# A change to a kernel

A Trainium2 kernel in raw Bass. Each change is traced through the code before it is run; then its result is given, and at the end why.

## The inputs

From the reference program:

~~~python
D_MODEL = 1024
BATCH = 1
SEQ = 256
DEPTH = 1
RWKV_HEADS = 8
RWKV_HD = 64
RWKV_W = RWKV_HEADS * RWKV_HD
DECAY_LORA = 64
ICLR_LORA = 64
VRES_LORA = 32
GATE_LORA = 128
LNX_EPS = 64e-5
SB_HEADS = 8
SB_HD = 64
SB_W = SB_HEADS * SB_HD
SB_BLOCK = 128
MEM_LEN = 256
MEM_HEADS = 4
MEM_HD = 128
MEM_W = MEM_HEADS * MEM_HD
N_BRANCH = 3
BRANCH_W = 512
D_FF = 2816
CONV_W = 3
NORM_EPS = 1e-6
RWKV_SPLITS = (RWKV_W, RWKV_W, RWKV_W, DECAY_LORA, ICLR_LORA, GATE_LORA)
RWKV_COLS = sum(RWKV_SPLITS)
IN_COLS = RWKV_COLS + 3 * SB_W + MEM_W + N_BRANCH * D_MODEL
D_MIX = D_MODEL
ATTN_HEADS = 8
ATTN_HD = 64
ATTN_W = ATTN_HEADS * ATTN_HD
MOBA_BLOCK = 256
MOBA_TOPK = 3
Q_BLOCK = 128
REC_HEADS = 4
REC_DK = 128
REC_DV = 128
REC_W = REC_HEADS * REC_DK
REC_VW = REC_HEADS * REC_DV
REC_CHUNK = 64
PEER_HEADS = 8
PEER_NKEYS = 128
PEER_N = PEER_NKEYS * PEER_NKEYS
PEER_DKEY = 256
PEER_TOPK = 16
PEER_TOKEN_BLOCK = 128
IN_COLS_2 = sum(IN_WIDTHS)
_drawn_inputs = setup_inputs
def setup_inputs(seed=0):
    out = dict(first_inputs(seed))
    for name, value in second_inputs(seed + 1).items():
        if name != "x":
            out[name + "_2"] = value
    return out
def setup_inputs(seed=0):
    import zlib
    import numpy as np
    out = dict(_drawn_inputs(seed))
    spreads = {}
    factors = {'decay_w2': 6.478,
     'iclr_a0': 4.214,
     'k_k': 29.915,
     'k_a': 2.948,
     'lnx_g': 13.854,
     'lnx_b': 30.951,
     'sb_q_norm_g': 18.298,
     'sb_k_norm_g': 15.928,
     'mem_norm_g': 8.0,
     'mem_q_norm_g': 8.0,
     'mem_k_norm_g': 8.0,
     'conv_b': 11.8,
     'rec_lb_logits_2': 3.026,
     'rec_norm_g_2': 46.088,
     'norm2_g_2': 47.09,
     'norm2_g': 4.732,
     'norm1_g_2': 2.788}
    for name, (base, spread) in spreads.items():
        noise = np.random.default_rng([zlib.crc32(name.encode()), seed]).standard_normal(out[name].shape)
        drawn = base * np.exp(spread * noise) if base else spread * noise
        out[name] = __import__('jax').numpy.asarray(drawn.astype(out[name].dtype))
    for name, factor in factors.items():
        out[name] = (out[name] * factor).astype(out[name].dtype)
    return out
~~~

## The kernel

This version passes the check below. Parts that the changes do not touch are left out, as marked.

~~~python
import numpy as np
import concourse.bass as bass
from concourse import mybir
F32 = mybir.dt.float32
U32 = mybir.dt.uint32
F32R = mybir.dt.float32r
ALU = mybir.AluOpType
ACT = mybir.ActivationFunctionType
AX = mybir.AxisListType
P = 128
T = 256
D = 1024
KT = D // P
# ... lines 14 to 22 left out
SLOTS = 4
# ... lines 24 to 92 left out
    for tt in range(2):
# ... lines 94 to 108 left out
def build(nc, A):
    sems = {}
    def S(name):
        if name not in sems:
            sems[name] = nc.semaphore(name).__enter__()
        return sems[name]
# ... lines 115 to 125 left out
    bank = [nc.psum_tensor(f"bank{i}", [P, 512], F32).__enter__() for i in range(8)]
# ... lines 127 to 211 left out
    normf, y_junk = late[:, N_LATE - SLOTS, :], ring[:, 1, :]
# ... lines 213 to 228 left out
    hf_in, hq_in, qk_in, hg_in = pj[:, 0:4, :], pj[:, 4:8, :], pj[:, 8:16, :], pj[:, 16:20, :]
    tok2 = at3(5120, 8, 2, P)
    cat = at3(7168, 8, T)
    hw = 13312
    hq, hk, hcum = (at3(hw + 1024 * i, 4, T) for i in range(3))
    hE, hX = ([at3(hw + 3072 + 2048 * n + 1024 * i, 4, T) for i in range(2)] for n in range(2))
    hf = hX[1]
    hacc = at3(hw + 7168, 2, 4, P)
    hx = at3(hw + 8192, 4, P)
    hnear, hmul = at3(hw + 8704, 8, NEAR), at3(hw + 8960, 8, NEAR)
    hrow = at3(hw + 9216, P)
    mbz, mbp, mbt = ([at3(23056 + 768 * n + 384 * i, 3 * P) for i in range(2)] for n in range(3))
    mbm, mbs, mbr = ([at3(25360 + 4 * n + 2 * i, 2) for i in range(2)] for n in range(3))
    lbv = at3(26656, 16)
    norm_at += [(at3(20992, KT, T), at3(26140, T), at3(26396, T)), (at3(20992, KT, T), at3(23040, T), at3(23296, T)),
                (at3(20992, KT, T), at3(23040, T), at3(23296, T))]
    rtok = at3(28680, 4)
    subk = at3(0, N_WQ, NK)
    qp = at3(2048, 4, T)
    scores = [at3(3072, 4, 2, NK), at3(4096, PH, 2, NK)]
    htok = at3(6144, 2, D)
    work, cand = at3(8192, T), at3(8448, T)
    top_v, top_f = at3(8704, 2, TOPK), at3(8736, 2, TOPK)
    top_i = at3(8768, 2, TOPK).bitcast(U32)
    sel_v, pos_u = at3(8800, TOPK), at3(8816, TOPK).bitcast(U32)
    place_u, place_f = at3(8832, 2, TOPK).bitcast(U32), at3(8864, 2, TOPK)
    key_f = at3(8896, 2 * TOPK)
    eqm = at3(8928, 2, TOPK, TOPK)
    soft = at3(9440, 2 * PH, TOPK)
    rsum, rinv = at3(9696, 2 * PH), at3(9712, 1)
    UVS = 8
    e_act, e_gelu = at3(9720, UVS), at3(9728, UVS)
    gate_p = at3(9736, 2, P)
    eidx = at3(9992, 2, P).bitcast(U32)
    uv = [at3(10248 + 2 * D * i, 2 * D) for i in range(UVS)]
    ss, rs = at3(26632, 2, 2), at3(26640, 2)
    diag = at3(27656, UVS, P)
    def bank_free(eng, tile):
        if tile >= SLOTS:
            sem, i = OWNER[tile - SLOTS]
            eng.wait_ge(S(sem), i + 1)
    def bank_of(stage, i):
        return bank[(TILE0[stage] + i) % SLOTS]
    def done(eng, ins, sem, n):
        ins.then_inc(S(sem), 1)
        eng.wait_ge(S(sem), n)
    def chain(eng, name):
        n = [0]
        def step(ins):
            n[0] += 1
            done(eng, ins, name, n[0])
        return step, n
    block = nc.Block().__enter__()
    @block.sync
    def _(sp):
        def load(slot, page, n):
            sp.dma_start(ring[:, slot, :], page).then_inc(S(f"page_in{slot}"), 16)
        for half in range(2):
            r = slice(4 * half, 4 * half + 4)
            sp.dma_start(x[:, r, :], A["xT"][:, r, :]).then_inc(S(f"x_in{half}"), 16)
            load(half, A["pages"][half], 1)
        for s in range(2, SLOTS):
            load(s, A["pages"][s], 1)
        def load_late(i):
            sp.dma_start(late[:, LATE_SLOT[i], :], A["pages"][LATE0 + i]).then_inc(S("late_in"), 16)
        for page in range(SLOTS, LATE0 - 1):
            if page - SLOTS in NTH and page - SLOTS not in EARLY:
                sp.wait_ge(S("lo_ready"), NTH[page - SLOTS])
            else:
                sp.wait_ge(S("page_done"), page - SLOTS + 1)
            load(page % SLOTS, A["pages"][page], 1)
            if PAGE0["out2"] <= page < PAGE0["out2"] + SLOTS:
                load_late(page - PAGE0["out2"])
        for page in range(PAGE0["wq"] - SLOTS, PAGE0["wq"]):
            sp.wait_ge(S("page_done"), page + 1)
            load_late(SLOTS + page % SLOTS)
            if page % SLOTS < SLOTS - 1:
                load_late(2 * SLOTS + page % SLOTS)
            else:
                sp.dma_start(normf, A["normf"]).then_inc(S("normf_in"), 16)
# ... lines 309 to 315 stand in the diff
    @block.tensor
    def _(pe):
        mm = nc.tensor.matmul
        def page_ready(page):
            if page in NTH:
                pe.wait_ge(S("lo_ready"), NTH[page])
            elif page >= LATE0:
                pe.wait_ge(S("late_in"), 16 * N_LATE)
            else:
                pe.wait_ge(S(f"page_in{page % SLOTS}"), 16 * (page // SLOTS + 1))
        def products(page, hi, lo):
            slot = page % SLOTS
            if page not in NTH:
                return [(ring[:, slot, :], hn if page in WHOLE else hi)]
            if page in EARLY:
                high, low = early_hi[(page - EARLY[0]) % SLOTS], ring_lo[:, slot, :]
                return [(high, hi), (high, lo), (low, hi)]
            return [(w_hi[:, slot, :], hi), (w_hi[:, slot, :], lo), (w_lo[:, slot, :], hi)]
        def linear(stage, hi, lo=None, by_token=False, part=None, ready=None, between=None):
            first, n = part or (0, TILES[stage])
            for b in range(first, first + n):
                page = PAGE0[stage] + b
                page_ready(page)
                bank_free(pe, TILE0[stage] + b)
                out, ways = bank_of(stage, b), products(page, hi, lo)
                for tt in range(2 if by_token else 1):
                    for k in range(KT):
                        if ready and b == 0:
                            pe.wait_ge(S(ready[0]), ready[1] + k + 1)
                        for n_, (w, y) in enumerate(ways):
                            w, y = w[:, k * P:(k + 1) * P], y[:, k, :]
                            flags = dict(start=k == 0 and n_ == 0, stop=k == KT - 1 and n_ == len(ways) - 1)
                            if by_token:
                                last = mm(out[:, tt * P:(tt + 1) * P], y[:, tt * P:(tt + 1) * P], w, **flags)
                            else:
                                last = mm(out[:, 0:T], w, y, **flags)
                        if between:
                            between(k)
                last.then_inc(S("page_done"), 1)
        def first_pages(n, stage, hi, lo, ready, late_from):
            for k0, k1 in ((0, late_from), (late_from, KT)):
                for b in range(n):
                    page = PAGE0[stage] + b
                    if k0 == 0:
                        page_ready(page)
                        bank_free(pe, TILE0[stage] + b)
                    ways = products(page, hi, lo)
                    for k in range(k0, k1):
                        if b == 0:
                            pe.wait_ge(S(ready[0]), ready[1] + k + 1)
                        for n_, (w, y) in enumerate(ways):
                            last = mm(bank_of(stage, b)[:, 0:T], w[:, k * P:(k + 1) * P], y[:, k, :], start=k == 0 and n_ == 0,
                                      stop=k == KT - 1 and n_ == len(ways) - 1)
                    if k1 == KT:
                        last.then_inc(S("page_done"), 1)
        def down():
            for j in range(KT):
                bank_free(pe, TILE0["down"] + j)
                out = bank_of("down", j)
                for k in range(FT):
                    n = FT * j + k
                    page, at = PAGE0["down"] + n // 8, n % 8
                    if at == 0:
                        page_ready(page)
                    if j == 0:
                        pe.wait_ge(S("ff_split"), k + 1)
                    for n_, (w, y) in enumerate(products(page, ff_hi, ff_lo)):
                        last = mm(out[:, 0:T], w[:, at * P:(at + 1) * P], y[:, k, :], start=k == 0 and n_ == 0,
                                  stop=k == FT - 1 and n_ == 2)
                    if at == 7:
                        last.then_inc(S("page_done"), 1)
        def branch(stage, n, first=0, last_b=4):
            for b in range(first, last_b):
                page = PAGE0[stage] + b
                page_ready(page)
                for t in range(2):
                    bank_free(pe, TILE0[stage] + 2 * b + t)
                    for k in range(4):
                        if n:
                            ways = products(page, y_hi[:, 4 * n - 4:4 * n, :], y_lo[:, 4 * n - 4:4 * n, :])
# ... lines 396 to 514 left out
        for tt in range(2):
# ... lines 516 to 883 left out
        for tt in range(2):
# ... lines 885 to 890 left out
        for tt in range(2):
# ... lines 892 to 902 left out
        for tt in range(2):
            for k in range(KT):
                mm(bank[2 * tt + k // 4][:, (k % 4) * P:(k % 4 + 1) * P], x[:, k, tt * P:(tt + 1) * P], ident, start=k % 4 == 0, stop=False)
        def add(tt, slot, i, stop):
            pe.wait_ge(S("diag_ready"), i)
            for j in range(2):
                last = mm(bank[2 * tt + j][:, :], diag[:, slot, :], uv[slot][:, D + j * 512:D + (j + 1) * 512], start=False, stop=stop)
                if tt and stop and j == 0:
                    last.then_inc(S("half_done"), 1)
            last.then_inc(S("row_used"), 1)
# ... lines 913 to 926 left out
    def _(act):
        step, _ = chain(act, "act_step")
        A_ = nc.scalar.activation
# ... lines 930 to 933 left out
        def norm_tile(i, stage, k, gain):
            if stage == "out":
# ... lines 936 to 941 left out
                A_(x_hi[:, k, :], new, ACT.Identity, scale=V(gain, k)).then_inc(S("x_hi"), 1)
                return
            act.wait_ge(S(stage + "_out"), k + 1)
            if i < 4:
                A_(x_hi[:, k, :], x[:, k, :], ACT.Identity, scale=V(gain, k)).then_inc(S("x_hi"), 1)
            if i >= 3:
                last = A_(hn[:, k, :], x[:, k, :], ACT.Identity, scale=V(gain, k))
# ... lines 949 to 1000 left out
        A_(tmp2, cc, ACT.Exp, scale=-1.0).then_inc(S("b_act"), 1)
# ... lines 1002 to 1006 left out
        for tt in range(2):
# ... lines 1008 to 1013 left out
        for q in range(2):
            last = A_(Mn[:, q::2, :], two(bank[4 + q][:, 0:T], NEAR), ACT.Copy, scale=-1.0)
# ... lines 1016 to 1051 left out
        def g_copy(c):
            act.wait_ge(S("b_pe"), B_PE[f"g{c}"])
            gp = Gs.rearrange("p (f o i) -> p f o i", o=2, i=64)
            A_(gp[:, :, 0, :], two(bank[4][:, 0:T], 64), ACT.Copy, scale=-1.0)
            A_(gp[:, :, 1, :], two(bank[5][:, 0:T], 64), ACT.Copy, scale=-1.0).then_inc(S("b_act"), 1)
# ... lines 1057 to 1099 left out
        def z_copy(half):
# ... lines 1101 to 1103 left out
            for h in range(4 * half, 4 * half + 4):
                A_(sbz[:, h, 0:T], bank[4 + h % 4][:, 0:T], ACT.Copy, scale=col[:, h:h + 1])
                last = A_(sbz[:, h, T:zc], bank[4 + h % 4][:, T:zc], ACT.Copy, scale=col[:, 8 + h:9 + h])
# ... lines 1107 to 1182 left out
        def up_centre(b):
# ... lines 1184 to 1186 left out
            A_(up_u[:, b % UU, :], up_h[b % HU], ACT.Identity, bias=V("conv_b", b), scale=V("conv_w2", b))\
# ... lines 1188 to 1226 left out
        def take_tokens(stage, i, first):
            tt = i % 2
            act.wait_ge(S("page_done"), PAGE0[stage] + i + 2 - tt)
            A_(tok2[:, first + i - tt:first + i - tt + 2, tt, :], two(bank_of(stage, i)[:, 0:2 * P], P), ACT.Copy, scale=rtok[:, tt:tt + 1])\
                .then_inc(S(stage + "_out"), 1)
        def h_exp(lv):
# ... lines 1233 to 1236 left out
            A_(e[:, :, 0:half], e[:, :, 0:half], ACT.Exp, scale=-1.0).then_inc(S("h_exp"), 1)
        def mb_exp(h):
# ... lines 1239 to 1241 left out
            for tt in range(2):
                r = slice(P * tt, P * (2 * tt + 1))
                last = A_(mbp[h % 2][:, r], mbz[h % 2][:, r], ACT.Exp, bias=mbm[h % 2][:, tt:tt + 1], scale=2.0 ** (-8.0 * (h + 1) / BH),
# ... lines 1245 to 1324 left out
            act.wait_ge(S("cat_rec"), h + 1)
            cat_high(4 + h)
        for j in range(KT):
            high_ahead(PAGE0["out2"] + j)
            if j:
                norm_tile(4, "out2", j - 1, "norm2_g_2")
        norm_tile(4, "out2", KT - 1, "norm2_g_2")
        high_ahead(PAGE0["wq"])
        def take_wq(b):
            act.wait_ge(S("page_done"), PAGE0["wq"] + b + 1)
            if b >= 4:
                act.wait_ge(S("score_up"), (b - 4) // 2 + 1)
            A_(qp[:, b % 4, :], bank[4 + b % 2][:, 0:T], ACT.Copy).then_inc(S("wq_out"), 1)
        def take_score(h):
            act.wait_ge(S("score_up"), h + 1)
            if h >= 4:
                act.wait_ge(S("rows_ready"), h - 3)
            for tt in range(2):
                A_(scores[tt][:, h if tt else h % 4, :, :], two(bank[6 + tt][:, 0:2 * NK], NK), ACT.Copy)\
                    .then_inc(S("score_taken"), 1)
        def soft_exp(j):
            act.wait_ge(S("soft_in"), j + 1)
            A_(soft[:, j, :], soft[:, j, :], ACT.Exp, accum_out=rsum[:, j:j + 1]).then_inc(S("soft_exp"), 1)
        def gelu(n):
            s, tt, m = n % UVS, n // P, n % P
            act.wait_ge(S("dot_ready"), n + 1)
            A_(e_gelu[:, s:s + 1], e_act[:, s:s + 1], ACT.Gelu).then_inc(S("gelu_ready"), 1)
            if m % TOPK == 0:
                act.wait_ge(S("gates_ready"), n // TOPK + 1)
            act.wait_ge(S("gelu_ready"), n + 1)
            A_(e_act[:, s:s + 1], e_gelu[:, s:s + 1], ACT.Copy, scale=gate_p[:, tt, m:m + 1]).then_inc(S("weight_ready"), 1)
            act.wait_ge(S("weight_ready"), n + 1)
            A_(diag[:, s, :], ident, ACT.Copy, scale=e_act[:, s:s + 1]).then_inc(S("diag_ready"), 1)
        for b in range(2):
            act.wait_ge(S("first_up"), b + 1)
            A_(qp[:, b, 0:P], bank[4 + b][:, 0:P], ACT.Copy).then_inc(S("first_in"), 1)
        act.wait_ge(S("first_score"), 1)
        A_(scores[0][:, 0, :, :], two(bank[6][:, 0:2 * NK], NK), ACT.Copy).then_inc(S("score_taken"), 1)
        act.wait_ge(S("norm_mean"), 5)
        A_(rtok[:, 2:4], rtok[:, 2:4], ACT.Sqrt).then_inc(S("norm_root"), 1)
        act.wait_ge(S("norm_inv"), 5)
        act.wait_ge(S("htok_up"), 1)
        for tt in range(2):
            for j in range(2):
                last = A_(htok[:, tt, j * 512:(j + 1) * 512], bank[2 * tt + j][:, :], ACT.Copy, scale=rtok[:, 2 + tt:3 + tt])
        last.then_inc(S("htok_in"), 1)
        for b in range(2):
            act.wait_ge(S("page_done"), PAGE0["wq"] + b + 1)
            A_(qp[:, b, P:T], bank[4 + b][:, P:T], ACT.Copy).then_inc(S("wq_out"), 1)
        soft_exp(0)
        A_(at3(9714, 1), ident[:, 0:1], ACT.Gelu)
        take_wq(2)
        act.wait_ge(S("score_up"), 1)
        A_(scores[1][:, 0, :, :], two(bank[7][:, 0:2 * NK], NK), ACT.Copy).then_inc(S("score_taken"), 1)
        take_wq(3)
        take_score(1)
        def y_square(tt, j):
            if tt and j == 0:
                act.wait_ge(S("half_done"), 1)
            else:
                act.wait_ge(S("row_used"), P * (tt + 1))
            A_(y_junk[:, j * 512:(j + 1) * 512], bank[2 * tt + j][:, :], ACT.Square, accum_out=ss[:, tt, j:j + 1])\
                .then_inc(S("y_sq"), 1)
        def y_root(tt):
            act.wait_ge(S("y_mean"), tt + 1)
            A_(rs[:, tt:tt + 1], rs[:, tt:tt + 1], ACT.Sqrt, scale=1.0 / D).then_inc(S("y_root"), 1)
        for j in range(2 * PH):
            for r in range(TOPK):
                gelu(j * TOPK + r)
                if j == PH and r in (4, 8):
                    y_square(0, r // 4 - 1)
                if j == PH + 1 and r == 4:
                    y_root(0)
                if j < 6 and r in (3, 6):
                    take_wq(2 * j + 4 + r // 6)
                if j < 6 and r == 8:
                    take_score(j + 2)
                if j + 1 < 2 * PH and r == (4 if j else 6):
                    soft_exp(j + 1)
        A_(e_gelu[:, 0:1], ident[:, 0:1], ACT.Sqrt)
# ... lines 1405 to 1410 stand in the diff
        v = nc.vector
        tt_ = v.tensor_tensor
        stt = v.scalar_tensor_tensor
        ts = v.tensor_scalar
        def norm_mean(i):
            dve.wait_ge(S("norm_sum"), i + 1)
            ts(norm_at[i][1], bank[4][:, 0:T], 1.0 / D, 1e-6, ALU.mult, ALU.add).then_inc(S("norm_mean"), 1)
        def norm_inv(i):
            dve.wait_ge(S("norm_root"), i + 1)
            done(dve, v.reciprocal(norm_at[i][2], norm_at[i][1]), "norm_inv", i + 1)
        def norm_apply(i, src, gain, dst, out_sem="norm_out"):
            for k in range(KT):
                last = stt(dst[:, k, :], src[:, k, :], V(gain, k), norm_at[i][2], ALU.mult, ALU.mult)
            last.then_inc(S(out_sem), 1)
        def norm_low(i, k, gain):
            dve.wait_ge(S("x_hi"), KT * (i - 2) + k + 1)
            stt(x_lo[:, k, :], x[:, k, :], V(gain, k), x_hi[:, k, :].bitcast(F32), ALU.mult, ALU.subtract)\
                .then_inc(S("x_split"), 1)
        def take(stage, i, b, dst):
            dve.wait_ge(S("page_done"), PAGE0[stage] + b + 1)
            tt_(dst[:, b, :], bank_of(stage, b)[:, 0:T], norm_at[i][2], ALU.mult).then_inc(S(stage + "_out"), 1)
        dve.wait_ge(S("vec_in"), 16)
        for k in range(KT):
            if k % 4 == 0:
                dve.wait_ge(S(f"x_in{k // 4}"), 16)
            ts(xg[:, k, :], x[:, k, :], V("norm1_g", k), None, ALU.mult).then_inc(S("xg_ready"), 1)
        def evict(b, shift=False):
            i = A_ORDER[b]
            dve.wait_ge(S("page_done"), PAGE0["in_a"] + b + 1)
            tt_(proj[:, i, :], bank_of("in_a", b)[:, 0:T], norm_at[0][2], ALU.mult).then_inc(S("in_a_out"), 1)
            if shift:
                d = shd[:, b % 4, :]
                dve.wait_ge(S("in_a_out"), b + 1)
                tt_(d[:, 1:T], proj[:, i, 0:T - 1], proj[:, i, 1:T], ALU.subtract)
                step(ts(d[:, 0:1], proj[:, i, 0:1], -1.0, None, ALU.mult))
                return stt(proj[:, i, :], d, V("mu", i), proj[:, i, :], ALU.mult, ALU.add)
        def level(lv):
            return many(cst(C_NEAR + NEAR * lv, NEAR), ITEMS)
        def near_cross(lv):
            dve.wait_ge(S("b_pe"), B_PE[f"pp{lv - 1}"])
            tt_(Cn, Mn, level(lv + 2), ALU.mult)
        def near_add(lv):
            dve.wait_ge(S("b_pe"), B_PE[f"dd{lv}"])
            dve.wait_ge(S("b_pe"), B_PE[f"dt{lv}"])
            tt_(DDn, DDn, two(bank[7][:, :], NEAR), ALU.add)
            tt_(DTn, DTn, two(bank[6][:, :], NEAR), ALU.add).then_inc(S("b_dve"), 1)
        def pairs_read(j):
            side, G = j // 4, j % 4
            dve.wait_ge(S("b_pe"), B_PE[f"pairs{j}"])
            for q in range(2):
                pb = bank[4 + q][:, :].rearrange("p (h s t) -> p h s t", h=2, s=2)
                hs = slice(4 * G + q, 4 * G + 4, 2)
                if side == 0:
                    ts(MT[:, hs, :], pb[:, :, 0, :], -1.0, None, ALU.mult)
                    last = tt_(RB[:, hs, :], pb[:, :, 1, :], incl, ALU.mult)
                else:
                    tt_(KA[:, hs, :], pb[:, :, 0, :], strict, ALU.mult)
                    last = tt_(RK[:, hs, :], pb[:, :, 1, :], incl, ALU.mult)
            last.then_inc(S("b_dve"), 1)
        strict, incl = many(cst(C_STRICT), 2), many(cst(C_INCL), 2)
        strict4 = many(cst(C_STRICT), 4)
        c4 = lambda t_: t_.rearrange("p a (c t) -> p a c t", t=P)
        sbq, sbk, mq = proj[:, 14:18, :], proj[:, 18:22, :], proj[:, 22:26, :]
        norm_mean(0)
        norm_inv(0)
        evict(0, True)
        evict(1, True).then_inc(S("b_dve"), 1)
        for b in range(2, 6):
            last = evict(b, True)
        step(last)
        for ft in range(4):
            last = ts(kk[:, ft, :], raw_k[:, ft, :], V("k_k", ft), None, ALU.mult)
        step(last)
        tt_(tmp2, kk, kk, ALU.mult).then_inc(S("b_dve"), 1)
        v.memset(DT, 0.0)
        dve.wait_ge(S("b_act"), B_ACT["lora_taken"])
        for ft in range(4):
            last = ts(tmp1[:, ft, :], iclr[:, ft, :], -1.0, V("k_a", ft), ALU.add, ALU.mult)
        step(last)
        stt(raw_k, tmp1, 1.0, raw_k, ALU.add, ALU.mult)
        evict(6, True)
        step(ts(logw, logw, DECAY_SCALE, None, ALU.mult))
# ... lines 1493 to 1498 left out
        ts(row[0:8, :], bank[6][0:8, 0:T], 1e-24, None, ALU.max).then_inc(S("b_dve"), 1)
# ... lines 1500 to 1509 left out
        v.reciprocal(row[0:8, :], row[0:8, :]).then_inc(S("b_dve"), 1)
# ... lines 1511 to 1552 left out
        done(dve, last, "b_dve", B_DVE["near_read"])
# ... lines 1554 to 1604 left out
        ts(row[0:12, :], bank[6][0:12, 0:T], cst(C_MEAN, 1)[0:12, :], 1e-6, ALU.mult, ALU.add)
        ts(col[:, 0:16], bank[7][:, 0:16], SHD * 1e-6, None, ALU.add)
        ts(col[:, 16:24], bank[7][:, 16:24], MHD * 1e-6, None, ALU.add).then_inc(S("b_dve"), 1)
        dve.wait_ge(S("b_pe"), B_PE["gn_var"])
        ts(row2[0:8, :], bank[4][0:8, 0:T], 1.0 / RHD, 64e-5, ALU.mult, ALU.add).then_inc(S("b_dve"), 1)
        dve.wait_ge(S("b_act"), B_ACT["qk_root"])
        v.reciprocal(row[0:12, :], row[0:12, :])
        v.reciprocal(col[:, 0:24], col[:, 0:24]).then_inc(S("b_dve"), 1)
        dve.wait_ge(S("b_act"), B_ACT["gn_root"])
        v.reciprocal(row2[0:8, :], row2[0:8, :]).then_inc(S("b_dve"), 1)
# ... lines 1615 to 1624 left out
        done(dve, last, "b_dve", B_DVE["mk"])
# ... lines 1626 to 1638 left out
        def logit(half):
# ... lines 1640 to 1644 left out
            ts(sbz[:, r, :], sbz[:, r, :], 0.0, None, ALU.min).then_inc(S("b_dve"), 1)
# ... lines 1646 to 1688 left out
        for h in range(MH):
            dve.wait_ge(S("b_pe"), B_PE["score"])
            for tt in range(2):
                last = ts(att_z[h][:, tt, :], bank[4 + h][:, tt * T:(tt + 1) * T], col[:, 16 + 4 * tt + h:17 + 4 * tt + h], None, ALU.mult)
            step(last)
            step(v.reduce_max(att_m[:, h, :], att_z[h], AX.X))
            ts(att_m[:, h, :], att_m[:, h, :], -1.0, None, ALU.mult).then_inc(S("b_dve"), 1)
        for h in range(MH):
            dve.wait_ge(S("b_act"), B_ACT[f"mexp{h}"])
            step(v.reciprocal(att_r[:, h, :], att_s[:, h, :]))
# ... lines 1699 to 1819 left out
        def mb_logits(h):
# ... lines 1821 to 1827 left out
            ts(m, m, -slope, None, ALU.mult).then_inc(S("att_z"), 1)
        def mb_share(h):
            p_, r_ = mbp[h % 2], mbr[h % 2]
            dve.wait_ge(S("att_e"), h + 1)
            step(v.reciprocal(r_, mbs[h % 2]))
            ts(p_[:, 0:P], p_[:, 0:P], r_[:, 0:1], None, ALU.mult)
            ts(p_[:, P:3 * P], p_[:, P:3 * P], r_[:, 1:2], None, ALU.mult).then_inc(S("att_p"), 1)
# ... lines 1835 to 1841 left out
        step(ts(lbv[:, 8:12], lbv[:, 4:8], -1.0, 1.0, ALU.mult, ALU.add))
        for h in range(GH):
            last = ts(hf[:, h, :], hE[0][:, h, :], lbv[:, 8 + h:9 + h], lbv[:, 4 + h:5 + h], ALU.mult, ALU.add)
        done(dve, last, "h_dve", H_DVE["f"])
        take("in2", 3, 4, pj)
        ts(hk, hf, -1.0, 1.0, ALU.mult, ALU.add).then_inc(S("h_dve"), 1)
# ... lines 1848 to 1858 left out
        for u in range(UNITS):
# ... lines 1860 to 1898 left out
            if u == 13:
                dve.wait_ge(S("h_pe"), H_PE["hn_sum"])
                ts(hrow[0:8, :], bank[4][0:8, 0:P], 1.0 / P, 1e-6, ALU.mult, ALU.add).then_inc(S("h_dve"), 1)
                cat_low(3)
                dve.wait_ge(S("h_act"), H_ACT["hn_root"])
                v.reciprocal(hrow[0:8, :], hrow[0:8, :]).then_inc(S("h_dve"), 1)
# ... lines 1905 to 1923 left out
        def resolve(tt, h, a, b, bits=4):
            r, n = slice(a, b), 1 << bits
            ts(place_u[:, 0, r], pos_u[:, r], bits, None, ALU.logical_shift_right)
            step(ts(place_u[:, 1, r], pos_u[:, r], n - 1, None, ALU.bitwise_and))
# ... lines 1928 to 1948 left out
        def rank(j):
            tt, h = j // PH, j % PH
            sc = [scores[tt][:, h if tt else h % 4, i, :] for i in range(2)]
            wk = [work[:, i * NK:(i + 1) * NK] for i in range(2)]
            dve.wait_ge(S("score_taken"), 2 * h + tt + 1)
            for i in range(2):
                last = v.max(top_v[:, i, 0:8], sc[i])
            at = mark(last)
            yield
            dve.wait_ge(S("dve_step"), at)
            for i in range(2):
                last = v.max_index(top_i[:, i, 0:8], top_v[:, i, 0:8], sc[i])
            if j == 0:
                step(last)
                stt(eidx[:, 0, 0:1], top_i[:, 0, 0:1], 7, top_i[:, 1, 0:1], ALU.logical_shift_left, ALU.bitwise_or).then_inc(S("row0_ready"), 1)
                step(tt_(two(cand[:, 0:64], 8), each(top_v[:, 0, 0:8], 8), many(top_v[:, 1, 0:8], 8), ALU.add))
                v.tensor_copy(top_f[:, :, 0:8], top_i[:, :, 0:8])
                step(v.max(sel_v[:, 0:8], cand[:, 0:64]))
                step(v.max_index(pos_u[:, 0:8], sel_v[:, 0:8], cand[:, 0:64]))
                for _ in resolve(0, 0, 0, 8, 3):
                    pass
                dve.wait_ge(S("rows_half"), 1)
            for i in range(2):
                last = v.match_replace(wk[i], top_v[:, i, 0:8], sc[i], -BIG)
            at = mark(last)
            yield
            dve.wait_ge(S("dve_step"), at)
            for i in range(2):
                last = v.max(top_v[:, i, 8:16], wk[i])
            step(last)
            for i in range(2):
                v.max_index(top_i[:, i, 8:16], top_v[:, i, 8:16], wk[i])
            at = mark(tt_(two(cand, TOPK), each(top_v[:, 0, :], TOPK), many(top_v[:, 1, :], TOPK), ALU.add))
            yield
            dve.wait_ge(S("dve_step"), at)
            v.tensor_copy(top_f, top_i)
            step(v.max(sel_v[:, 0:8], cand))
            v.max_index(pos_u[:, 0:8], sel_v[:, 0:8], cand)
            yield
            step(v.match_replace(work, sel_v[:, 0:8], cand, -BIG))
            at = mark(v.max(sel_v[:, 8:16], work))
            yield
            dve.wait_ge(S("dve_step"), at)
            step(v.max_index(pos_u[:, 8:16], sel_v[:, 8:16], work))
            ts(soft[:, j, :], sel_v, sel_v[:, 0:1], rtok[:, 2 + tt:3 + tt], ALU.subtract, ALU.mult).then_inc(S("soft_in"), 1)
            yield
            yield from resolve(tt, h, 0 if j else TOPK // 2, TOPK)
            dve.wait_ge(S("rows_ready"), j + 1)
            yield
        def experts(j):
            tt, h = j // PH, j % PH
            dve.wait_ge(S("soft_exp"), j + 1)
            step(v.reciprocal(rinv, rsum[:, j:j + 1]))
            ts(gate_p[:, tt, h * TOPK:(h + 1) * TOPK], soft[:, j, :], rinv, None, ALU.mult).then_inc(S("gates_ready"), 1)
            for r in range(TOPK):
                n, s = j * TOPK + r, r % UVS
                dve.wait_ge(S(f"row_in{s}"), 16 * (n // UVS + 1))
                stt(uv[s][:, 0:D], uv[s][:, 0:D], 1.0, htok[:, tt, :], ALU.mult, ALU.mult, accum_out=e_act[:, s:s + 1])\
                    .then_inc(S("dot_ready"), 1)
                if j == 0 and r < PARTS // 2:
                    next(ranks[1])
                    next(ranks[1])
                elif j and r < PARTS - EARLY and j + 1 < 2 * PH:
                    next(ranks[j + 1])
                elif r >= TOPK - EARLY and j + 2 < 2 * PH:
                    next(ranks[j + 2])
        PARTS, EARLY = 10, 4
        ranks = [rank(j) for j in range(2 * PH)]
        first = ranks[0]
        next(first)
        dve.wait_ge(S("norm_sum"), 5)
        ts(rtok[:, 2:4], bank[0][:, 0:2], 1.0 / D, 1e-6, ALU.mult, ALU.add).then_inc(S("norm_mean"), 1)
        next(first)
        dve.wait_ge(S("norm_root"), 5)
        done(dve, v.reciprocal(rtok[:, 2:4], rtok[:, 2:4]), "norm_inv", 5)
        for _ in first:
            pass
        dve.wait_ge(S("htok_in"), 1)
        def y_mean(tt):
            dve.wait_ge(S("y_sq"), 2 * tt + 2)
# ... lines 2029 to 2038 stand in the diff
            experts(j)
            if j == PH:
# ... lines 2041 to 2046 stand in the diff
    def _(pool):
        def low(n):
            slot = SPLIT[n] % SLOTS
            pool.wait_ge(S("hi_ready"), n + 1)
            if SPLIT[n] in EARLY:
                high = early_hi[(SPLIT[n] - EARLY[0]) % SLOTS].bitcast(F32)
                nc.gpsimd.tensor_tensor(ring_lo[:, slot, :], ring[:, slot, :], high, ALU.subtract).then_inc(S("lo_ready"), 1)
                return
            nc.gpsimd.tensor_tensor(w_lo[:, slot, :], ring[:, slot, :], w_hi[:, slot, :].bitcast(F32), ALU.subtract)\
                .then_inc(S("lo_ready"), 1)
        def gather(n):
            slot, tt, m = n % UVS, n // P, n % P
            if n == 0:
                pool.wait_ge(S("row0_ready"), 1)
            elif n == 1:
                pool.wait_ge(S("rows_half"), 1)
            elif n == 5:
                pool.wait_ge(S("norm_sum"), 5)
            elif n == TOPK // 2:
                pool.wait_ge(S("rows_ready"), 1)
            elif n % TOPK == 0:
                pool.wait_ge(S("rows_ready"), n // TOPK + 1)
            if n >= UVS:
                pool.wait_ge(S("row_used"), n - UVS + 1)
            nc.gpsimd.indirect_dma_start(out=uv[slot], out_offset=None, in_=A["experts"],
                                         in_offset=bass.IndirectOffsetOnAxis(ap=eidx[:, tt, m:m + 1], axis=0))\
                .then_inc(S(f"row_in{slot}"), 16)
        for i in range(2):
            a = norm_at[i][0]
            pool.wait_ge(S("sq"), KT * (i + 1))
            if i:
                pool.wait_ge(S("b_dve"), B_DVE["kk_sq"])
            for j, n in enumerate((4, 2, 1)):
                nc.gpsimd.tensor_tensor(a[:, 0:n, :], a[:, 0:n, :], a[:, n:2 * n, :], ALU.add).then_inc(S("sq_tree"), 1)
                pool.wait_ge(S("sq_tree"), 3 * i + j + 1)
        for n in range(len(SPLIT)):
            low(n)
        for g in range(2 * P):
            gather(g)
    block.__exit__(None, None, None)
def kernel(**inputs):
    import concourse.bacc as _bacc
    from concourse.bass_utils import run_bass_kernel_spmd as _run
    a = {k: np.asarray(v) for k, v in inputs.items()}
    def feat(m):
        r, f = m.shape
        return np.ascontiguousarray(m.reshape(r, f // P, P).transpose(2, 1, 0))
    def cols(m):
        i, o = m.shape
        return m.reshape(i // P, P, o // P, P).transpose(2, 1, 0, 3).reshape(o // P, P, i)
    def branch(n):
        return cols(a["w_branch"][0, n]).reshape(4, 2, P, 512).transpose(0, 2, 1, 3).reshape(4, P, PAGE)
    w_in, w_up, kv, w2 = a["w_in"][0], a["w_up"][0], a["w_mem_kv"][0], a["w_in_2"][0]
    gate = cols(w_in[:, 3840:6912])
    up = cols(w_up)
    up = np.stack([up[:FT], up[FT:]], axis=1).reshape(2 * FT, P, D)
    down = cols(a["w_down"][0]).reshape(KT, P, FT, P).transpose(0, 2, 1, 3).reshape(N_DOWN, 8, P, P).transpose(0, 2, 1, 3)
    down = down.reshape(N_DOWN, P, PAGE)
    pages = np.concatenate([
        cols(np.concatenate([w_in[:, 0:2816], w_in[:, 3328:3840]], axis=1))[A_ORDER],
        cols(w_in[:, 2816:3328]), cols(kv[:, 0:512]), cols(kv[:, 512:1024]),
        gate[0:16], branch(0), gate[16:24], branch(2), branch(1), cols(a["w_out"][0]), up, down,
        cols(w2[:, 2048:2560]), cols(w2[:, 1536:2048]), cols(w2[:, 1024:1536]),
        np.stack([cols(w2[:, 0:512]), cols(w2[:, 512:1024])], axis=1).reshape(N_QK, P, D),
        cols(w2[:, 2560:3072]), cols(w2[:, 3072:3584]), cols(a["w_out_2"][0]), cols(a["peer_wq_2"][0])], axis=0)
    assert pages.shape == (N_PAGES, P, PAGE), pages.shape
    def vcol(m):
        return m.reshape(-1, P).T
    def pairs(m):
        t = m.reshape(2, FT, P).transpose(1, 0, 2).reshape(2 * FT, P)
        return t.T
    lb = a["rec_lb_logits_2"]
    vec = np.concatenate([
        vcol(a["shift_mu"]), vcol(a["norm1_g"]), vcol(a["decay_w0"]), vcol(a["iclr_a0"]), vcol(a["k_k"]), vcol(a["k_a"]),
        vcol(a["r_k"]), vcol(a["lnx_g"]), vcol(a["lnx_b"]), vcol(np.tile(a["sb_q_norm_g"][0], 2)),
        vcol(np.tile(a["sb_k_norm_g"][0], 2)), vcol(a["mem_norm_g"]), vcol(a["mem_q_norm_g"]), vcol(a["mem_k_norm_g"]),
        vcol(a["norm2_g"]), pairs(a["conv_w"][0, 0]), pairs(a["conv_w"][0, 1]), pairs(a["conv_w"][0, 2]), pairs(a["conv_b"][0]),
        vcol(a["norm1_g_2"]), vcol(lb[0]), vcol(lb[1]), vcol(a["rec_norm_g_2"]), vcol(a["norm2_g_2"])],
        axis=1)
    sub = a["peer_subkeys_2"][0].reshape(N_WQ, NK, P).transpose(2, 0, 1)
    dram = {
        "const": constants(), "vec": vec, "xT": feat(a["x"][0]), "memT": feat(a["mem"][0]), "pages": pages,
        "decay_w2": a["decay_w2"][0], "iclr_a2": a["iclr_a2"][0], "gate_g2": a["gate_g2"][0], "subkT": sub,
        "normf": np.broadcast_to(a["normf_g_2"], (P, D)),
# ... lines 2131 to 2138 left out
    args["out"] = nc.dram_tensor("out_tok", (2, P, D), F32, kind="ExternalOutput").ap()
    build(nc, args)
    r = _run(nc, [arrays], core_ids=[0])
    return np.ascontiguousarray(r.results[0]["out_tok"]).reshape(1, T, D)
~~~

## The check

Each version is built for the chip and then run in the instruction-level simulator with its race detector on. The run must end, and the outputs must be finite and agree with the reference within bounds. A version can fail by a data race, a semaphore race, a deadlock, NaN or inf, wrong values, a read of memory that it has not written, or a refusal by the build. The simulator fills memory that was never written with NaN and refuses most reads of bytes that still belong to an earlier tile.

## Change 1, to the kernel above

~~~diff
--- before.py
+++ after.py
@@ -309,7 +309,10 @@
         sp.wait_ge(S("page_done"), PAGE0["wq"] + 1)
         load((LATE0 - 1) % SLOTS, A["pages"][LATE0 - 1], 1)
         for n in range(4):
-            sp.wait_ge(S("final_out"), n + 1)
+            if n == 2:
+                sp.wait_ge(S("final_act"), 1)
+            else:
+                sp.wait_ge(S("final_out"), min(n + 1, 3))
             half = slice(n % 2 * 512, n % 2 * 512 + 512)
             sp.dma_start(A["out"][n // 2, :, half], htok[:, n // 2, half]).then_inc(S("out_stored"), 16)
         sp.wait_ge(S("out_stored"), 64)
@@ -1405,6 +1408,8 @@
         y_square(1, 0)
         y_square(1, 1)
         y_root(1)
+        act.wait_ge(S("y_inv"), 1)
+        A_(htok[:, 1, 0:512], htok[:, 1, 0:512], ACT.Copy, scale=rs[:, 1:2]).then_inc(S("final_act"), 1)
     @block.vector
     def _(dve):
         step, step_n = chain(dve, "dve_step")
@@ -2029,10 +2034,12 @@
             ts(rs[:, tt:tt + 1], ss[:, tt, 0:1], ss[:, tt, 1:2], D * 1e-6, ALU.add, ALU.add).then_inc(S("y_mean"), 1)
         def y_out(tt):
             dve.wait_ge(S("y_root"), tt + 1)
-            step(v.reciprocal(rs[:, tt:tt + 1], rs[:, tt:tt + 1]))
-            if tt == 0:
+            if tt:
+                done(dve, v.reciprocal(rs[:, 1:2], rs[:, 1:2]), "y_inv", 1)
+            else:
+                step(v.reciprocal(rs[:, 0:1], rs[:, 0:1]))
                 dve.wait_ge(S("normf_in"), 16)
-            for j in range(2):
+            for j in range(tt, 2):
                 half = slice(j * 512, j * 512 + 512)
                 stt(htok[:, tt, half], bank[2 * tt + j][:, :], rs[:, tt:tt + 1], normf[:, half], ALU.mult, ALU.mult).then_inc(S("final_out"), 1)
         for j in range(2 * PH):
@@ -2041,6 +2048,8 @@
                 y_mean(0)
             if j == PH + 1:
                 y_out(0)
+        dve.wait_ge(S("y_sq"), 3)
+        tt_(htok[:, 1, 0:512], bank[2][:, :], normf[:, 0:512], ALU.mult)
         y_mean(1)
         y_out(1)
     @block.gpsimd
~~~

### Trace

1. The diff, hunk by hunk.
- Sync: store n=2 (`htok[:, 1, 0:512]`) now waits on new `final_act` at 1. The others wait on `final_out` at `min(n + 1, 3)`, which gives 1, 2 and 3.
- Scalar: after `y_root(1)`, a wait on new `y_inv` at 1, then an in-place Copy of `htok[:, 1, 0:512]` scaled by `rs[:, 1:2]`, incrementing `final_act`.
- Vector, `y_out`: for tt=1 the reciprocal goes through `done(..., "y_inv", 1)` instead of `step`. The loop is `range(tt, 2)`, so tt=1 handles only j=1.
- Vector tail: before `y_mean(1)`, a wait on `y_sq` at 3, then `tt_(htok[:, 1, 0:512], bank[2][:, :], normf[:, 0:512], ALU.mult)` with no increment.

2. Counts on `final_out`. `y_out(0)` runs j=0 and j=1, giving values 1 and 2. `y_out(1)` runs j=1 only, giving 3. The sync stores: n=0 waits 1 for `htok[:, 0, 0:512]`, n=1 waits 2 for the upper half of tt=0, n=2 waits `final_act` 1, and n=3 waits 3 for `htok[:, 1, 512:1024]`. Does any wait ask for 4? `min(n + 1, 3)` caps n=3 at 3, exactly the increment of the write it stores. All increments come from one engine whose queue the Trainium skill's tensor-engine page calls strict FIFO, so the third cannot stand in for the second. The final `out_stored` wait of 64 still has four stores of 16 behind it.

3. The early read of `bank[2]`. Has the tensor engine finished with it? In `add`, the j=0 product for tt=1 with `stop` carries `last.then_inc(S("half_done"), 1)`. On ScalarE, `y_square(1, 0)` waits `half_done` at 1, reads `bank[2]` and raises `y_sq`. The order of squares is (0,0), (0,1), (1,0), (1,1), all on ScalarE, so `y_sq` equal to 3 is the completion of the (1,0) square. The calls that give `stop` its value are left out, but the printed ScalarE read of `bank[2]` rests on the same `half_done`, and the new VectorE read follows that read. The chain is matmul, `half_done`, square, `y_sq`, new multiply.

4. A bank conflict while the multiply runs? The remaining tensor work is the j=1 product into `bank[2 * 1 + 1]`, bank 3. `y_square(1, 1)` waits `row_used` at 256 and then also reads bank 3. The new multiply reads bank 2 only. The skill's PSUM page makes collisions a matter of the same bank and quadrant, so banks 2 and 3 do not meet. ScalarE's own read of bank 2 is already over by `y_sq` 3. No conflict.

5. Overwriting `htok[:, 1, 0:512]` early: do expert dots still read it? `experts(j)` for the second half reads `htok[:, tt, :]` through `stt(..., accum_out=e_act...)`. The last is n=255 and raises `dot_ready` to 256. `gelu(255)` waits `dot_ready` at `n + 1`, then leads to `diag_ready`; `add` begins with `pe.wait_ge(S("diag_ready"), i)`. So the final j=0 product, `half_done` and `y_sq` 3 all come after the last dot. The call's exact `i` is left out, but ScalarE's program also runs all 256 `gelu` calls, each waiting on its dot, before it reaches `y_square(1, 0)`. That alone closes the question. The pending stores n=0 and n=1 read only `htok[:, 0, ...]`.

6. Is `normf` loaded by then? `y_out(0)` waits `normf_in` at 16 on VectorE, and it is called when `j == PH + 1`, inside the loop that precedes the new multiply. The move of that wait into the `else` arm leaves it on tt=0. `y_junk` is `ring[:, 1, :]`, a different buffer from `late`, so the squares do not write over `normf`.

7. The handover from the multiply to ScalarE. The multiply has no increment; does `y_inv` cover it? VectorE's order is the multiply, the `rs` sum of `y_mean(1)` (after `y_sq` 4), a wait on `y_root` 2, then the reciprocal carrying `y_inv`. The Vector page says the next operation does not start until the pipe empties, but warns that this drain is not a visibility fence for a same-engine read-after-write. No following VectorE instruction reads `htok[:, 1, 0:512]`, so the warning is not met there. For ScalarE, the signal is on a later engine instruction of a FIFO queue, not on a sequencer-only nop, and two further VectorE instructions, with a cross-engine round trip between them, follow the multiply. The in-place Copy is thus ordered after the multiply.

8. The scalar operand. `y_root(1)` writes `rs[:, 1:2]` on ScalarE; VectorE waits `y_root` 2, inverts it in place and signals `y_inv`. ScalarE waits `y_inv` 1 before the Copy reads it. VectorE's own `stt` for j=1 follows `done`, whose `eng.wait_ge(S(sem), n)` closes the same-engine dependency the drain would not. Both then only read `rs`.

9. Does dropping `step` upset `dve_step`? `step` advances the Python count of `chain` together with the semaphore's increment, so dropping a `step` call leaves the count and the semaphore equal. Nothing printed on VectorE after `y_out(1)` waits on `dve_step`.

10. A cycle? VectorE waits `y_sq` 3, which needs ScalarE to finish its gelus and PE to finish the last products. Every dot and gate was issued before that wait. Next `y_sq` 4 comes from `y_square(1, 1)`, which does not wait on VectorE's new line. `y_mean` 2 feeds `y_root(1)`, whose `y_root` 2 feeds the reciprocal, whose `y_inv` feeds the Copy. The edges run one way, and sync at n=2 blocks no engine that produces them.

11. Legality and values. The multiply has one PSUM input and one SBUF input, `[128, 512]` fp32, within the one-PSUM-input rule, and an SBUF output. The Copy takes a `[P, 1]` scale, the form ScalarE's ACTIVATE accepts, element by element in place. The result is `bank * normf * rs` in place of `(bank * rs) * normf`: the same product apart from fp32 rounding. Two semaphores are added; the kernel's total cannot be formed because lines are left out, and neither new name appears elsewhere in the printed lines.

12. Weighing. No fault has been found. The riskiest access is the new unsignalled write of `htok[:, 1, 0:512]`: its start is guarded by `dve.wait_ge(S("y_sq"), 3)` and its handover by the later reciprocal's `y_inv`, met by `act.wait_ge(S("y_inv"), 1)`. The remaining doubt is the unseen semaphore total and how the detector credits the FIFO handover. The forecast is that the version passes.

Verdict before the run: it passes the check (chance of passing: 92 in 100).

### Result

The version passed the check. It also gave the right result on a Trainium2 chip.

## Why change 1 passed

A near version failed with a data race:

~~~text
PsumBankConflict: PSUM bank conflict (core 0): Activation READ(bank2) and the earlier DVE READ(bank2) both use PSUM bank 2, partitions 0-31, and nothing orders them: the earlier instruction is DVE instruction #1494 and engine Activation is only synchronized with DVE instructions through #1493.
Prior Instruction I-12485 : DVE TensorTensor wait:S[half_done]>=1 out=[dt.float32@arena_block2_set+7168:[[28912, 128], [1, 512]]] in=[dt.float32@bank2_set:[[512, 128], [1, 512]], dt.float32@late_set+7168:[[12288, 128], [1, 512]]] op=AluOpType.mult 
[cut]
~~~

From that version to this one:

~~~diff
--- before.py
+++ after.py
@@ -310,8 +310,8 @@
         load((LATE0 - 1) % SLOTS, A["pages"][LATE0 - 1], 1)
         for n in range(4):
-            if n < 3:
-                sp.wait_ge(S("final_out"), n + 1)
+            if n == 2:
+                sp.wait_ge(S("final_act"), 1)
             else:
-                sp.wait_ge(S("final_act"), 1)
+                sp.wait_ge(S("final_out"), min(n + 1, 3))
             half = slice(n % 2 * 512, n % 2 * 512 + 512)
             sp.dma_start(A["out"][n // 2, :, half], htok[:, n // 2, half]).then_inc(S("out_stored"), 16)
@@ -1410,5 +1410,5 @@
         y_root(1)
         act.wait_ge(S("y_inv"), 1)
-        A_(htok[:, 1, 512:D], htok[:, 1, 512:D], ACT.Copy, scale=rs[:, 1:2]).then_inc(S("final_act"), 1)
+        A_(htok[:, 1, 0:512], htok[:, 1, 0:512], ACT.Copy, scale=rs[:, 1:2]).then_inc(S("final_act"), 1)
     @block.vector
     def _(dve):
@@ -2037,9 +2037,8 @@
             if tt:
                 done(dve, v.reciprocal(rs[:, 1:2], rs[:, 1:2]), "y_inv", 1)
-                ts(htok[:, 1, 0:512], htok[:, 1, 0:512], rs[:, 1:2], None, ALU.mult).then_inc(S("final_out"), 1)
-                return
-            step(v.reciprocal(rs[:, tt:tt + 1], rs[:, tt:tt + 1]))
-            dve.wait_ge(S("normf_in"), 16)
-            for j in range(2):
+            else:
+                step(v.reciprocal(rs[:, 0:1], rs[:, 0:1]))
+                dve.wait_ge(S("normf_in"), 16)
+            for j in range(tt, 2):
                 half = slice(j * 512, j * 512 + 512)
                 stt(htok[:, tt, half], bank[2 * tt + j][:, :], rs[:, tt:tt + 1], normf[:, half], ALU.mult, ALU.mult).then_inc(S("final_out"), 1)
@@ -2050,8 +2049,6 @@
             if j == PH + 1:
                 y_out(0)
-        dve.wait_ge(S("half_done"), 1)
+        dve.wait_ge(S("y_sq"), 3)
         tt_(htok[:, 1, 0:512], bank[2][:, :], normf[:, 0:512], ALU.mult)
-        dve.wait_ge(S("row_used"), 2 * P)
-        tt_(htok[:, 1, 512:D], bank[3][:, :], normf[:, 512:D], ALU.mult)
         y_mean(1)
         y_out(1)
~~~

The easiest place to break is the early `tt_(htok[:, 1, 0:512], bank[2][:, :], normf[:, 0:512], ALU.mult)`, because ScalarE's `y_square(1, 0)` reads bank 2 at about the same time. `dve.wait_ge(S("y_sq"), 3)` keeps them apart. ScalarE issues its squares in order and each raises `y_sq` by one, so the value 3 is the completion of `y_square(1, 0)`.

The near version waited on `half_done` at 1 instead. That semaphore says only that the tensor engine has finished bank 2, and it releases VectorE and ScalarE together. The message names exactly that pair: the DVE TensorTensor with `S[half_done]>=1` reading bank 2, and an Activation READ of bank 2, "nothing orders them".

The deciding rule comes from the Trainium skill's PSUM page and the message agrees with it: two engines on one bank and quadrant must be ordered, even when both only read.

The rest of the handover also holds. Bank 3 is read on VectorE only after `y_root` reaches 2, which follows `y_square(1, 1)`. The in-place Copy waits on `y_inv`, raised by a reciprocal behind the multiply, and the store of that half waits on `final_act`.

The trace in hindsight. The forecast was right. Steps 3 and 4 decided it: `half_done`, then the square, then `y_sq` at 3, then the multiply, with only bank 3 left to the other engines. The near version's message confirms that dropping the square from that chain races. Step 3 noted that the calls giving `stop` its value are left out, and step 5 that the `i` passed to `add` is; both closed on printed lines. The pass settles, for the build and the detector, step 12's doubts over the semaphore total and over the FIFO handover through `y_inv`.

To carry over. When a PSUM read on one engine is moved earlier, check that it waits for the other engine's read of the same bank, not only for the matmul that both readers wait on.
